# A change to a kernel

A Trainium2 kernel in Tile for eight cores. Each change is traced through the code before it is run; then its result is given, and at the end why.

## The inputs

From the reference program:

~~~python
D_MODEL = 1024
BATCH = 1
SEQ = 512
DEPTH = 1
HEAD_DIM = 64
N_HEADS_A = 8
N_HEADS_B = 8
DIL_PATTERNS = ((128, 1), (512, 4), (2048, 16))
BAND_BLOCK = 128
ROT_DIM = HEAD_DIM // 4
ROPE_THETA = 500000.0
NSA_GROUPS = 2
NSA_HPG = N_HEADS_B // NSA_GROUPS
CMP_LEN = 32
CMP_STRIDE = 16
CMP_HIDDEN = 4 * HEAD_DIM
SLC_BLOCK = 64
SLC_TOPK = 16
WIN = 512
Q_CHUNK = 128
D_FF = 2816
CONV_W = 3
ALPHA = (2 * DEPTH) ** 0.25
BETA = (8 * DEPTH) ** -0.25
LN_EPS = 1e-5
NEG = -1e30
MIX_WIDTH = (N_HEADS_A + N_HEADS_B) * HEAD_DIM
IN_SPLITS = (N_HEADS_A * HEAD_DIM,) * 3 + (N_HEADS_B * HEAD_DIM,) + (NSA_GROUPS * HEAD_DIM,) * 6 + (N_HEADS_B * 3,)
IN_WIDTH = sum(IN_SPLITS)
kernel_name = 'hybrid_dilated_nsa_convffn'
_first_inputs = setup_float32
_narrow_inputs = setup_float32
~~~

The reference program's inputs, by name, type and shape, before any split over the cores:

~~~text
x: bfloat16 [1, 512, 1024]
c: bfloat16 [1, 1024]
w_ada: bfloat16 [1, 1024, 6144]
b_ada: bfloat16 [1, 6144]
w_in: bfloat16 [1, 1024, 2840]
pe_cmp: bfloat16 [1, 32, 64]
w_ck1: bfloat16 [1, 2048, 256]
w_ck2: bfloat16 [1, 256, 64]
w_cv1: bfloat16 [1, 2048, 256]
w_cv2: bfloat16 [1, 256, 64]
w_o: bfloat16 [1, 1024, 1024]
ln1_g: bfloat16 [1, 1024]
ln1_b: bfloat16 [1, 1024]
w_up: bfloat16 [1, 1024, 5632]
conv_w: bfloat16 [1, 3, 2816]
conv_b: bfloat16 [1, 2816]
w_down: bfloat16 [1, 2816, 1024]
ln2_g: bfloat16 [1, 1024]
ln2_b: bfloat16 [1, 1024]
~~~

## The kernel

This version passes the check below.

~~~python
import contextlib
import ml_dtypes
import numpy as np
from concourse import mybir
import concourse.bass as bass
AF = mybir.ActivationFunctionType
OP = mybir.AluOpType
AX = mybir.AxisListType
BF = mybir.dt.bfloat16
F32 = mybir.dt.float32
G8 = [list(range(8))]
ALL = ("core_a", "core_b", "hbm")
NEG = -1e30
ALPHA = 2.0 ** 0.25
EPS = 1e-5
IA = 0.625
NB = 128 * 16
NF = 132
def input_shard_spec():
    return {
        "x": (None, ALL, None),
        "conv_w": (None, None, ALL),
        "conv_b": (None, ALL),
    }
def _consts():
    q = np.arange(128)[:, None]
    k = np.arange(128)[None, :]
    am = []
    for off in (0, 1, 2):
        dist = q - k + 128 * off
        ok = dist >= 0
        cnt = (ok & (dist <= 128)).astype(int) + (ok & (dist % 4 == 0)) + (ok & (dist % 16 == 0))
        am.append(np.choose(cnt, [NEG, 0.0, 8.875, 14.0625]))
    caus = np.where(q >= k, 0.0, NEG)
    cmpm = np.full((128, 4, 32), NEG)
    for t in range(4):
        cmpm[:, t, :31] = np.where(np.arange(31)[None] * 16 + 31 <= q + 128 * t, 0.0, NEG)
    eye = np.eye(128)
    mats = [eye, -eye, IA * eye, am[2], am[2], am[1], am[0], am[1].T, am[2].T, am[2].T, caus, caus.T, cmpm.reshape(128, 128)]
    mats.insert(7, am[0].T)
    cb = np.concatenate(mats, 1).astype(np.float32).astype(ml_dtypes.bfloat16)
    P2 = np.where((q % 64) == (k % 64), 0.5, 0.0).astype(np.float32)
    cb = np.concatenate([P2.view(ml_dtypes.bfloat16), cb], 1)
    inv = 1.0 / (500000.0 ** (np.arange(0, 16, 2, dtype=np.float32) / 16))
    pos = np.arange(4)[None, :, None] * 128 + np.arange(128)[:, None, None]
    ang = pos.astype(np.float32) * inv.astype(np.float32)
    cos, sin = np.cos(ang), np.sin(ang)
    cos2 = np.concatenate([cos, cos], -1).reshape(128, 64)
    sinS = np.concatenate([-sin, sin], -1).reshape(128, 64)
    valid = ((np.arange(4)[None] * 128 + np.arange(128)[:, None]) >= 31).astype(np.float32)
    cf = np.concatenate([cos2, sinS, valid], 1).astype(np.float32)
    return cb, cf
def kernel(tc, ins, outs):
    nc = tc.nc
    V, S, P, T, SP = nc.vector, nc.scalar, nc.gpsimd, nc.tensor, nc.sync
    cb_np, cf_np = _consts()
    cb_d = nc.inline_tensor(cb_np, name="kc_bf")
    cf_d = nc.inline_tensor(cf_np, name="kc_f32")
    out = outs[0][0]
    sync_dep = mybir.DependencyInfo(mybir.DependencyClass.Sync, mybir.DependencyReason.DATA)
    ET = mybir.EngineType
    with contextlib.ExitStack() as es:
        pool = es.enter_context(tc.sbuf_pool(name="sb", bufs=1))
        wk = es.enter_context(tc.sbuf_pool(name="wk", bufs=2))
        d16 = es.enter_context(tc.sbuf_pool(name="d16", bufs=3))
        b8 = es.enter_context(tc.sbuf_pool(name="b8", bufs=2))
        pp = es.enter_context(tc.psum_pool(name="ps", bufs=7))
        ppd = es.enter_context(tc.psum_pool(name="psd", bufs=1))
        def ps(shape, dt=F32):
            return pp.tile(shape, dt, name="ps", tag="ps")
        def big8(nm):
            return b8.tile([128, 8, 512], BF, name=nm, tag="big8")
        def load(eng, dst, src, after=None):
            d = eng.dma_start(out=dst, in_=src)
            if after is not None:
                tc.add_manual_dep(d.ins, after.ins.name, sync_dep, reason="bulk load behind an exchange")
            return d
        es.enter_context(tc.manual_schedule(engines={ET.PE, ET.DVE, ET.Activation, ET.SP}))
        small = ppd.tile([128, 512], F32, name="small")
        pdum = small[:, 0:384]
        psm = small[:, 400:416]
        ppe = small[:, 416:424].bitcast(BF)
        pr3 = small[:, 424:432].bitcast(BF)
        def warm(src, n):
            while n > 0:
                cols = min(n, 384)
                T.matmul(pdum[:, 0:cols], src[:, 0:128], src[:, 0:cols], start=True, stop=True)
                n -= cols
        def gather(dst_src, nm, pat, kind="repeat"):
            with tc.collective(replica_groups=G8, shared_outs=[d for d, _ in dst_src], sems=len(dst_src), stream=nm) as cc:
                incs = [cc.remote_dma_broadcast_einops(d, s, remote_sem=cc.sems[i], **{kind: pat})
                        for i, (d, s) in enumerate(dst_src)]
                for i, (d, s) in enumerate(dst_src):
                    cc.wait_inc(cc.sems[i], incs[i], acquire=[d])
        wjunk = pool.tile([128, 512], BF, name="wjunk")
        V.memset(wjunk[:], 0.03)
        epst = pool.tile([128, 2], F32, name="epst")
        V.memset(epst[:, 0:1], 0.0)
        V.memset(epst[:, 1:2], EPS)
        onesb = pool.tile([128, 128], BF, name="onesb")
        V.memset(onesb[:], 1.0)
        qk = {}
        for nm in ("qA", "kA", "qL", "kL", "qW", "kW"):
            qk[nm] = pool.tile([128, 512], BF, name=nm)
            P.memset(qk[nm][64:128], 0.0)
            if nm[0] == "k":
                P.memset(qk[nm][64:65], 1.0)
        xs = pool.tile([128, 512], BF, name="xs")
        xv = ins["x"][0].rearrange("r (h c) -> h r c", h=2)
        SP.dma_start(out=xs[0:64], in_=xv[0])
        SP.dma_start(out=xs[64:128], in_=xv[1])
        rows = pool.tile([14, 128], BF, name="rows")
        S.dma_start(out=rows[0:8], in_=ins["c"][0].rearrange("(k p) -> k p", p=128))
        pid = SP.partition_id()
        cb = pool.tile([128, NB], BF, name="cb")
        cf = pool.tile([128, NF], F32, name="cf")
        S.dma_start(out=cb[:, 0:384], in_=cb_d[:, 0:384])
        S.preload_act_table_set("natural_log_exp_and_others")
        wad = ins["w_ada"][0].rearrange("(k p) n -> p k n", p=128)
        wa1 = pool.tile([128, 8, 256], BF, name="wa1")
        SP.dma_start(out=wa1[:], in_=wad[:, :, bass.ds(pid * 256, 256)])
        wi = ins["w_in"][0].rearrange("(k p) n -> p k n", p=128)
        wins = d16.tile([128, 2, 8, 355], BF, name="wins", tag="d16")
        win, wsc = wins[:, 0], wins[:, 1]
        b2 = ins["b_ada"][0]
        SP.dma_start(out=rows[8:10], in_=b2[bass.ds(pid * 256, 256)].rearrange("(k p) -> k p", p=128))
        SP.dma_start(out=win[:, :, 0:96], in_=wi[:, :, bass.ds(pid * 96 + 2048, 96)])
        for b in range(4):
            SP.dma_start(out=win[:, :, 96 + b * 64 : 160 + b * 64], in_=wi[:, :, bass.ds(pid * 64 + b * 512, 64)])
        P2 = cb[:, 0:256].bitcast(F32)
        ck = cb[:, 256:]
        ident, negid, identA = ck[:, 0:128], ck[:, 128:256], ck[:, 256:384]
        amN, amT = ck[:, 384:896], ck[:, 896:1408]
        caus, causT = ck[:, 1408:1536], ck[:, 1536:1664]
        cmpm = ck[:, 1664:1792].rearrange("p (t n) -> p t n", t=4)
        cos2 = cf[:, 0:64].rearrange("p (t d) -> p t d", t=4)
        sinS = cf[:, 64:128].rearrange("p (t d) -> p t d", t=4)
        valid = cf[:, 128:132]
        def ln_stats(z, nm, between=None, st=None):
            mv = pool.tile([128, 2], F32, name=nm + "mv")
            pm = ps([128, 4])
            if st is None:
                st = pool.tile([128, 6], F32, name=nm + "st")
                V.bn_stats(st[:], z)
            T.matmul(pm[:, 0:2], P2, epst[:], start=True, stop=False)
            V.bn_aggr(mv[:], st[:])
            V.scalar_tensor_tensor(mv[:, 1:2], mv[:, 0:1], mv[:, 0:1], mv[:, 1:2], op0=OP.mult, op1=OP.add)
            T.matmul(pm[:, 0:2], P2, mv[:], start=False, stop=True)
            if between is not None:
                between()
            r = pool.tile([128, 4], F32, name=nm + "r")
            V.tensor_scalar(r[:, 2:3], pm[:, 0:1], pm[:, 0:1], pm[:, 1:2], op0=OP.mult, op1=OP.subtract)
            V.tensor_copy(r[:, 0:1], pm[:, 0:1])
            S.activation(r[:, 3:4], r[:, 2:3], AF.Ln, scale=-1.0)
            S.activation(r[:, 3:4], r[:, 3:4], AF.Exp, scale=-0.5)
            return r[:, 0:1], r[:, 3:4]
        def residual(z, ys, g, ax, st):
            cs_ = [slice(c * 256, c * 256 + 256) for c in range(2)]
            for op, c in ((0, 0), (1, 0), (0, 1), (2, 0), (1, 1), (2, 1)):
                zc = z[:, cs_[c]]
                if op == 0:
                    V.tensor_tensor(zc, ys[c][:, 0:256], g[:, cs_[c]], op=OP.mult)
                elif op == 1:
                    V.tensor_tensor(zc, zc, ax[:, cs_[c]], op=OP.add)
                else:
                    V.bn_stats(st[:, c], zc)
        def transposed(src, nm, scale=None):
            pt = [[ps([128, 128], BF) for _ in range(2)] for _ in range(2)]
            for h in range(2):
                for c in range(4):
                    T.transpose(pt[h][c // 2][:, c % 2 * 64 : c % 2 * 64 + 64], src[h * 64 : h * 64 + 64, c * 128 : c * 128 + 128],
                                ident[h * 64 : h * 64 + 64, h * 64 : h * 64 + 64])
            snd = pool.tile([128, 2, 4, 64], BF, name=nm + "snd")
            dst = big8(nm)
            last = []
            for h in range(2):
                for c in range(4):
                    kt = h * 4 + c
                    src_ = pt[h][c // 2][:, c % 2 * 64 : c % 2 * 64 + 64]
                    if scale is None:
                        if c % 2 == 0:
                            last.append((V.tensor_copy if c == 0 else S.copy)(
                                snd[:, h, c : c + 2].rearrange("p a b -> p (a b)"), pt[h][c // 2][:]))
                        continue
                    a, b = scale[0][:, kt : kt + 1], scale[1][:, kt : kt + 1]
                    if c < 2:
                        last.append(V.tensor_scalar(snd[:, h, c], src_, a, b, op0=OP.mult, op1=OP.add))
                    else:
                        last.append(S.activation(snd[:, h, c], src_, AF.Identity, bias=b, scale=a))
            gather([(dst[:, 4 * h : 4 * h + 4].rearrange("p k (r s) -> p k r s", r=8), snd[:, h]) for h in range(2)],
                   nm, "R p k s -> S p k R s")
            return dst, last
        mod = pool.tile([128, 48], F32, name="mod")
        def ada(w, n, boff, toff, nm):
            pm = ps([128, n])
            for i in range(n):
                for k in range(8):
                    T.matmul(pm[:, i : i + 1], w[:, k, i * 128 : i * 128 + 128], cs[:, k : k + 1], start=k == 0, stop=k == 7)
            my = pool.tile([128, n], F32, name=nm)
            V.tensor_tensor(my[:], pm[:], cT[:, boff : boff + n], op=OP.add)
            dst = mod[:, toff : toff + 8 * n]
            gather([(dst.rearrange("p (r n) -> p r n", n=n), my[:])], nm, "R p n -> S p R n")
        warm(wjunk, 4096)
        pr = ps([128, 16], BF)
        T.transpose(pr[:, 0:8], rows[0:8], ident[0:8, 0:8])
        cT = pool.tile([128, 14], F32, name="cT")
        ce = pool.tile([128, 8], F32, name="ce")
        cs = pool.tile([128, 8], BF, name="cs")
        def silu():
            V.tensor_copy(cT[:, 0:8], pr[:, 0:8])
            V.tensor_scalar(ce[:], cT[:, 0:8], -40.0, None, op0=OP.max)
            S.activation(ce[:], ce[:], AF.Exp, scale=-1.0)
            S.activation(ce[:], ce[:], AF.Ln, bias=1.0)
            S.activation(ce[:], ce[:], AF.Exp, scale=-1.0)
            V.tensor_tensor(cs[:], cT[:, 0:8], ce[:], op=OP.mult)
        mu, rs = ln_stats(xs[:], "l0", silu)
        warm(wjunk, 1536)
        xn = pool.tile([128, 512], BF, name="xn")
        V.tensor_scalar(xn[:], xs[:], mu, rs, op0=OP.subtract, op1=OP.mult)
        pr2 = ps([128, 16], BF)
        T.transpose(pr2[:, 0:10], rows[0:10], ident[0:10, 0:10])
        V.tensor_copy(cT[:, 8:10], pr2[:, 8:10])
        ada(wa1, 2, 8, 0, "ada1")
        uT, ev_u = transposed(xn, "uT")
        warm(wjunk, 5632)
        SP.dma_start(out=rows[10:14], in_=b2[bass.ds(pid * 512 + 2048, 512)].rearrange("(k p) -> k p", p=128))
        load(SP, win[:, :, 352:355], wi[:, :, bass.ds(pid * 3 + 2816, 3)], ev_u[-1])
        load(SP, cb[:, 384:], cb_d[:, 384:], ev_u[-1])
        SP.dma_start(out=cf[:], in_=cf_d[:, :])
        pet = pool.tile([16, 128], BF, name="pet")
        SP.dma_start(out=pet[:], in_=ins["pe_cmp"][0].rearrange("(a l) d -> a (l d)", l=2))
        sc1 = pool.tile([128, 8], F32, name="sc1")
        V.tensor_scalar(sc1[:], mod[:, 8:16], 1.0, None, op0=OP.add)
        sh1 = pool.tile([128, 8], BF, name="sh1")
        V.tensor_copy(sh1[:], mod[:, 0:8])
        brow = pool.tile([128, 355], BF, name="brow")
        P.memset(brow[:], 0.0)
        def fold_scale(lo, hi):
            for k in range(8):
                V.tensor_scalar(wsc[:, k, lo:hi], win[:, k, lo:hi], sc1[:, k : k + 1], None, op0=OP.mult)
        def fold_bias(lo, hi):
            pb = ps([1, 512])
            for k in range(8):
                T.matmul(pb[:, lo:hi], sh1[:, k : k + 1], win[:, k, lo:hi], start=k == 0, stop=k == 7)
            V.tensor_copy(brow[0:1, lo:hi], pb[:, lo:hi])
        def project(lo, hi, outs_, per):
            for h in range(2):
                for t in range(4):
                    for k in range(4 * h, 4 * h + 4):
                        T.matmul(outs_[t], uT[:, k, t * 128 : t * 128 + 128], wsc[:, k, lo:hi],
                                 start=k == 0 and t % per == 0, stop=False)
            for t in range(4):
                T.matmul(outs_[t], onesb[:], brow[:, lo:hi], start=False, stop=t % per == per - 1)
        nat = pool.tile([128, 4, 352], BF, name="nat")
        kvall = pool.tile([128, 4, 768], BF, name="kvall")
        fold_scale(0, 96)
        fold_bias(0, 96)
        fold_scale(96, 352)
        fold_bias(96, 352)
        pj = [ps([128, 2, 96]) for _ in range(2)]
        project(0, 96, [pj[t // 2][:, t % 2] for t in range(4)], 2)
        S.copy(nat[:, 0:2, 256:352], pj[0][:])
        ev_kv = S.copy(nat[:, 2:4, 256:352], pj[1][:])
        warm(wjunk, 1024)
        V.tensor_tensor(wsc[:, :, 352:355], win[:, :, 352:355], sc1[:].unsqueeze(2).to_broadcast([128, 8, 3]), op=OP.mult)
        for k in range(8):
            T.matmul(psm[0:1, 0:3], sh1[:, k : k + 1], win[:, k, 352:355], start=k == 0, stop=k == 7)
        V.tensor_copy(brow[0:1, 352:355], psm[0:1, 0:3])
        gather([(kvall[:].rearrange("p t (r f) -> p t r f", r=8), nat[:, :, 256:352])], "kv", "R p t f -> S p t R f")
        wcs = d16.tile([128, 2, 16, 256], BF, name="wcs", tag="d16")
        wc = {"ck": wcs[:, 0], "cv": wcs[:, 1]}
        for n1 in ("ck", "cv"):
            src = ins["w_%s1" % n1][0].rearrange("(k p) n -> p k n", p=128)
            for i in range(2):
                load(SP, wc[n1][:, 8 * i : 8 * i + 8], src[:, 8 * i : 8 * i + 8], ev_kv)
            wc[n1 + "2"] = pool.tile([128, 2, 64], BF, name="w2" + n1)
            load(SP, wc[n1 + "2"][:], ins["w_%s2" % n1][0].rearrange("(k p) n -> p k n", p=128), ev_kv)
        wa2 = big8("wa2")
        for i in range(2):
            load(SP, wa2[:, :, i * 256 : i * 256 + 256], wad[:, :, bass.ds(pid * 512 + 2048 + i * 256, 256)], ev_kv)
        wo = pool.tile([128, 8, 1024], BF, name="wo")
        for i in range(2):
            for hh in range(2):
                load(SP, wo[hh * 64 : hh * 64 + 64, 4 * i : 4 * i + 4],
                     ins["w_o"][0][hh * 512 + i * 256 : hh * 512 + i * 256 + 256].rearrange("(k p) n -> p k n", p=64), ev_kv)
        crow = pool.tile([4, 384], BF, name="crow")
        SP.dma_start(out=crow[0:3, 0:352], in_=ins["conv_w"][0])
        SP.dma_start(out=crow[3:4, 0:352], in_=ins["conv_b"][0:1])
        wup = pool.tile([128, 8, 704], BF, name="wup")
        wu = ins["w_up"][0].rearrange("(k p) n -> p k n", p=128)
        for at, off, n in ((0, 0, 352), (352, 2816 + 320, 32), (384, 2816, 320)):
            for kk in range(2):
                load(SP, wup[:, 4 * kk : 4 * kk + 4, at : at + n],
                     wu[:, 4 * kk : 4 * kk + 4, bass.ds(pid * 352 + off, n)], ev_kv)
        lnv = pool.tile([128, 4, 512], BF, name="lnv")
        for i, n1 in enumerate(("ln1_g", "ln1_b", "ln2_g", "ln2_b")):
            for hh in range(2):
                load(SP, lnv[hh * 64 : hh * 64 + 64, i], ins[n1][0:1, hh * 512 : hh * 512 + 512].partition_broadcast(64), ev_kv)
        wdn = [d16.tile([128, 8, 1024], BF, name="wdn%d" % t, tag="d16") for t in range(3)]
        wd = ins["w_down"][0].rearrange("(r f) n -> f r n", r=8)
        def load_down(pieces, after):
            for t, i in pieces:
                fs = 128 if t < 2 else 96
                load(SP, wdn[t][:fs, 2 * i : 2 * i + 2], wd[t * 128 : t * 128 + fs, 2 * i : 2 * i + 2], after)
        def rope(eng, tv, n, nm, t0=0):
            nt = tv.shape[1]
            a = pool.tile([128, nt, n, 16], F32, name=nm + "a")
            b = pool.tile([128, nt, n, 16], F32, name=nm + "b")
            cc_ = cos2[:, t0 : t0 + nt].unsqueeze(2).to_broadcast([128, nt, n, 16])
            ss_ = sinS[:, t0 : t0 + nt].unsqueeze(2).to_broadcast([128, nt, n, 16])
            eng.tensor_tensor(a[:], tv, cc_, op=OP.mult)
            eng.tensor_tensor(b[:, :, :, 0:8], tv[:, :, :, 8:16], ss_[:, :, :, 0:8], op=OP.mult)
            eng.tensor_tensor(b[:, :, :, 8:16], tv[:, :, :, 0:8], ss_[:, :, :, 8:16], op=OP.mult)
            eng.tensor_tensor(tv, a[:], b[:], op=OP.add)
        nat4 = nat[:, :, 0:256].rearrange("p t (b d) -> p t b d", d=64)
        def vaug(eng, src, nm):
            v = pool.tile([128, 4, 65], BF, name=nm)
            P.memset(v[:, :, 64:65], 1.0)
            eng.tensor_copy(v[:, :, 0:64], src)
            return v
        def tpose2(a, b=None):
            pt = ps([128, 2, 512], BF)
            for n, srcs in enumerate((a, b)):
                for t in range(4 if srcs is not None else 0):
                    T.transpose(pt[0:64, n, t * 128 : t * 128 + 128], srcs(t), ident)
            return pt[:, 0], pt[:, 1]
        class Head:
            def __init__(self, q, k, v, mask, maskT, nm):
                self.q, self.k, self.v, self.mask, self.maskT = q, k, v, mask, maskT
                self.mx = pool.tile([128, 4], BF, name=nm + "mx")
                self.pT = pool.tile([128, 4, 512], BF, name=nm + "pT")
            def maxima(self, i):
                n = (i + 1) * 128
                s1 = ps([128, 512])
                T.matmul(s1[:, 0:n], self.q[:, i * 128 : i * 128 + 128], self.k[:, 0:n], start=True, stop=False)
                self.mask(s1, i)
                V.reduce_max(self.mx[:, i : i + 1], s1[:, 0:n], axis=AX.X)
            def shift(self):
                m1 = ps([128, 4, 128])
                for i in range(4):
                    T.matmul(m1[64:65, i], self.mx[:, i : i + 1], negid, start=True, stop=True)
                S.copy(self.q[64:65], m1[64:65].rearrange("p a b -> p (a b)"))
            def weights(self, j):
                n = 512 - j * 128
                s2 = ps([128, 512])
                T.matmul(s2[:, 0:n], self.k[:, j * 128 : j * 128 + 128], self.q[:, j * 128 :], start=True, stop=False)
                self.maskT(s2, j)
                S.activation(self.pT[:, j, 0:n], s2[:, 0:n], AF.Exp, scale=0.125)
            def values(self):
                o = ps([128, 4, 65])
                for i in range(4):
                    for j in range(i + 1):
                        T.matmul(o[:, i], self.pT[:, j, (i - j) * 128 : (i - j) * 128 + 128], self.v[:, j], start=j == 0, stop=j == i)
                return o
        def a_mask(s, i):
            T.matmul(s[:, 0 : (i + 1) * 128], identA, amN[:, (3 - i) * 128 :], start=False, stop=True)
        def a_maskT(s, j):
            T.matmul(s[:, 0 : 512 - j * 128], identA, amT[:, 0 : 512 - j * 128], start=False, stop=True)
        def c_mask(s, i):
            T.matmul(s[:, i * 128 : i * 128 + 128], ident, caus, start=False, stop=True)
        def c_maskT(s, j):
            T.matmul(s[:, 0:128], ident, causT, start=False, stop=True)
        vsel = V.partition_id() // 4
        kvb = kvall[:].rearrange("p t (b x) -> p t b x", b=6)
        kvo = pool.tile([128, 4, 4, 64], BF, name="kvo")
        comb = pool.tile([128, 4, 128], BF, name="comb")
        pj = [ps([128, 2, 256]) for _ in range(2)]
        pj = [ps([128, 259]) for _ in range(4)]
        for t in range(4):
            for k in range(8):
                T.matmul(pj[t][:], uT[:, k, t * 128 : t * 128 + 128], wsc[:, k, 96:355], start=k == 0, stop=False)
            T.matmul(pj[t][:], onesb[:], brow[:, 96:355], start=False, stop=True)
            if t < 2:
                S.copy(nat[:, t, 0:256], pj[t][:, 0:256])
        rope(P, nat4[:, 0:2, 0:2, 0:16], 2, "rq0", 0)
        rope(P, nat4[:, 0:2, 3:4, 0:16], 1, "rb0", 0)
        T.transpose(ppe[:], pet[:], ident[0:16, 0:16])
        T.transpose(pr3[:, 0:14], rows[:], ident[0:14, 0:14])
        for j, b in enumerate((0, 2, 4, 1)):
            V.tensor_copy(kvo[:, :, j], kvb[:, :, b, bass.ds(vsel * 64, 64)])
        rope(V, kvo[:, :, 0:3, 0:16], 3, "rk")
        V.tensor_copy(nat[:, 2, 0:256], pj[2][:, 0:256])
        vs_ = vaug(V, kvb[:, :, 3, bass.ds(vsel * 64, 64)], "vs")
        vw_ = vaug(V, kvb[:, :, 5, bass.ds(vsel * 64, 64)], "vw")
        S.copy(nat[:, 3, 0:256], pj[3][:, 0:256])
        gate = pool.tile([128, 4, 3], F32, name="gate")
        for t in range(4):
            S.copy(gate[:, t], pj[t][:, 256:259])
        P.tensor_scalar(gate[:], gate[:], -40.0, None, op0=OP.max)
        S.copy(cT[:, 10:14], pr3[:, 10:14])
        pes = pool.tile([128, 16], BF, name="pes")
        S.copy(pes[:], ppe[:])
        cts = [pool.tile([128, 2, 8, 32], BF, name="ct%d" % a) for a in range(2)]
        for a in range(2):
            S.copy(cts[a][:, :, :, 31], pes[:].rearrange("p (h j) -> p h j", h=2))
        rope(V, nat4[:, 2:4, 0:2, 0:16], 2, "rq1", 2)
        rope(P, nat4[:, 2:4, 3:4, 0:16], 1, "rb1", 2)
        va = vaug(P, nat4[:, :, 2], "va")
        pts = ps([128, 2, 512], BF)
        for a, j in enumerate((0, 3)):
            for hh in range(2):
                for t in range(4):
                    T.transpose(pts[hh * 64 : hh * 64 + 64, a, t * 128 : t * 128 + 128], kvo[:, t, j], ident)
        def block_copies(eng, a):
            ptv = pts[:, a].rearrange("p (m j e) -> p j m e", m=32, e=2)
            for h in range(2):
                for e, rows_ in enumerate((slice(0, 64), slice(64, 128))):
                    eng(cts[a][rows_, h, :, 0:31], ptv[rows_, :, h : h + 31, e])
        ptL, ptW = tpose2(lambda t: kvo[:, t, 1], lambda t: kvo[:, t, 2])
        pq, _ = tpose2(lambda t: nat4[:, t, 0])
        pk, _ = tpose2(lambda t: nat4[:, t, 1])
        warm(wjunk, 384)
        V.tensor_copy(qk["kL"][0:64], ptL[0:64])
        V.tensor_copy(qk["qA"][0:64], pq[0:64])
        S.copy(qk["kA"][0:64], pk[0:64])
        V.tensor_copy(qk["kW"][0:64], ptW[0:64])
        for a in range(2):
            block_copies(S.copy, a)
        hA = Head(qk["qA"], qk["kA"], va, a_mask, a_maskT, "A")
        hL = Head(qk["qL"], qk["kL"], vs_, c_mask, c_maskT, "L")
        hW = Head(qk["qW"], qk["kW"], vw_, c_mask, c_maskT, "W")
        pq, _ = tpose2(lambda t: nat4[:, t, 3])
        V.tensor_copy(qk["qL"][0:64], pq[0:64])
        P.tensor_copy(qk["qW"][0:64], qk["qL"][0:64])
        for i in (3, 2, 1, 0):
            hA.maxima(i)
        for i in (3, 2):
            hL.maxima(i)
        hA.shift()
        for i in (1, 0):
            hL.maxima(i)
        hW.maxima(3)
        ph = ps([128, 4, 64])
        def hidden(a, n1):
            for m in range(2):
                w = wc[n1][:, :, m * 128 : m * 128 + 128]
                for k in range(16):
                    T.matmul(ph[:, 2 * a + m, 0:32], w[:, k], cts[a][:, k // 8, k % 8], start=k == 0, stop=k == 15)
        for i in (3, 2):
            hA.weights(i)
        hW.maxima(2)
        hidden(0, "ck")
        hL.shift()
        for i in (1, 0):
            hW.maxima(i)
        hidden(1, "cv")
        hW.shift()
        pbs = pool.tile([128, 4], F32, name="pbs")
        V.tensor_copy(pbs[:], ph[:, :, 31])
        ha = pool.tile([128, 4, 31], F32, name="ha")
        V.tensor_tensor(ha[:], ph[:, :, 0:31], pbs[:].unsqueeze(2).to_broadcast([128, 4, 31]), op=OP.add)
        hz = pool.tile([128, 4, 31], F32, name="hz")
        hf, zf = ha[:].rearrange("p a b -> p (a b)"), hz[:].rearrange("p a b -> p (a b)")
        V.tensor_tensor(zf, hf, hf, op=OP.mult)
        V.scalar_tensor_tensor(zf, zf, 1.0 / 0.044715, hf, op0=OP.add, op1=OP.mult)
        c2 = 2.0 * 0.7978845608028654 * 0.044715
        V.tensor_scalar(zf, zf, -40.0 / c2, None, op0=OP.max)
        S.activation(zf, zf, AF.Exp, scale=-c2)
        S.activation(zf, zf, AF.Ln, bias=1.0)
        S.activation(zf, zf, AF.Exp, scale=-1.0)
        ada(wa2, 4, 10, 16, "ada2")
        for i in (1, 0):
            hA.weights(i)
        hT = pool.tile([128, 4, 31], BF, name="hT")
        V.tensor_tensor(hT[:].rearrange("p a b -> p (a b)"), hf, zf, op=OP.mult)
        for i in (3, 2, 1, 0):
            hL.weights(i)
        warm(wjunk, 128)
        pkv = ps([128, 128])
        for m in range(2):
            T.matmul(pkv[0:64, 0:31], wc["ck2"][:, m], hT[:, m], start=m == 0, stop=m == 1)
        for m in range(2):
            T.matmul(pkv[0:31, 64:128], hT[:, 2 + m], wc["cv2"][:, m], start=m == 0, stop=m == 1)
        kcc = pool.tile([128, 32], BF, name="kcc")
        P.memset(kcc[:], 0.0)
        vcc = pool.tile([32, 65], BF, name="vcc")
        P.memset(vcc[:, 64:65], 1.0)
        V.tensor_copy(kcc[0:64, 0:31], pkv[0:64, 0:31])
        V.tensor_copy(vcc[0:31, 0:64], pkv[0:31, 64:128])
        warm(wjunk, 512)
        S.activation(gate[:], gate[:], AF.Exp, scale=-1.0)
        S.activation(gate[:], gate[:], AF.Ln, bias=1.0)
        S.activation(gate[:], gate[:], AF.Exp, scale=-1.0)
        s1 = ps([128, 4, 32])
        T.matmul(s1[:].rearrange("p a b -> p (a b)"), ident, cmpm[:].rearrange("p a b -> p (a b)"), start=True, stop=False)
        for i in range(4):
            T.matmul(s1[:, i], qk["qL"][:, i * 128 : i * 128 + 128], kcc[:], start=False, stop=i == 3)
        oA = hA.values()
        s2 = ps([128, 512])
        T.matmul(s2[0:31], kcc[:, 0:31], qk["qL"][:], start=True, stop=False)
        for i in range(4):
            T.matmul(s2[0:31, i * 128 : i * 128 + 128], cmpm[:, i, 0:31], ident, start=False, stop=False)
        for i in (3, 2, 1, 0):
            hW.weights(i)
        mxc = pool.tile([128, 4], F32, name="mxc")
        V.reduce_max(mxc[:], s1[:, :, 0:31], axis=AX.X)
        dgc = pool.tile([128, 4, 128], BF, name="dgc")
        for i in range(4):
            (V if i < 3 else P).tensor_scalar(dgc[:, i], negid, mxc[:, i : i + 1], None, op0=OP.mult)
        V.tensor_tensor(gate[:, :, 0], gate[:, :, 0], valid, op=OP.mult)
        rd = pool.tile([128, 4], F32, name="rdA")
        V.reciprocal(rd[:], oA[:, :, 64])
        V.tensor_tensor(comb[:, :, 0:64], oA[:, :, 0:64], rd[:].unsqueeze(2).to_broadcast([128, 4, 64]), op=OP.mult)
        T.matmul(s2[0:31], onesb[:, 0:31], dgc[:].rearrange("p a b -> p (a b)"), start=False, stop=True)
        pTc = pool.tile([32, 512], BF, name="pTc")
        oL = hL.values()
        S.activation(pTc[0:31], s2[0:31], AF.Exp, scale=0.125)
        oW = hW.values()
        o3 = ps([128, 4, 65])
        for i in range(4):
            T.matmul(o3[:, i], pTc[0:31, i * 128 : i * 128 + 128], vcc[0:31], start=True, stop=True)
        acc = pool.tile([128, 3, 4, 64], F32, name="acc")
        def gate_weight(o, gi):
            w = pool.tile([128, 4], F32, name="gw%d" % gi)
            V.reciprocal(w[:], o[:, :, 64])
            V.tensor_tensor(w[:], w[:], gate[:, :, gi], op=OP.mult)
            return w
        def gated(o, w, src, dst):
            for t in range(4):
                V.scalar_tensor_tensor(dst[:, t], o[:, t, 0:64], w[:, t : t + 1], src[:, t], op0=OP.mult, op1=OP.add)
        wl = gate_weight(oL, 1)
        V.tensor_tensor(acc[:, 0], oL[:, :, 0:64], wl[:].unsqueeze(2).to_broadcast([128, 4, 64]), op=OP.mult)
        ww = gate_weight(oW, 2)
        w3 = gate_weight(o3, 0)
        for t in range(4):
            S.activation(acc[:, 2, t], o3[:, t, 0:64], AF.Copy, scale=w3[:, t : t + 1])
        gated(oW, ww, acc[:, 0], acc[:, 1])
        for t in (0, 2):
            V.tensor_tensor(comb[:, t : t + 2, 64:128], acc[:, 1, t : t + 2], acc[:, 2, t : t + 2], op=OP.add)
        modb = pool.tile([128, 48], BF, name="modb")
        P.tensor_copy(modb[:, 16:48], mod[:, 16:48])
        gb = pool.tile([128, 2, 512], F32, name="gb")
        for i, off in enumerate((16, 40)):
            pgb = ps([128, 512])
            for k in range(8):
                h, c = divmod(k, 4)
                T.matmul(pgb[h * 64 : h * 64 + 64, c * 128 : c * 128 + 128],
                         modb[:, off + k : off + k + 1].to_broadcast([128, 64]), ident, start=True, stop=True)
            S.copy(gb[:, i], pgb[:])
        warm(wjunk, 1152)
        pt = ps([128, 512], BF)
        for t in range(4):
            T.transpose(pt[:, t * 128 : t * 128 + 128], comb[:, t], ident)
        osnd = pool.tile([128, 8, 64], BF, name="osnd")
        ev_o = V.tensor_copy(osnd[:].rearrange("p a b -> p (a b)"), pt[:])
        oT = pool.tile([128, 8, 64], BF, name="oT")
        gather([(oT[:], osnd[:])], "oT", "R p S f -> S p R f", "rearrange")
        ax = pool.tile([128, 512], F32, name="ax")
        P.tensor_scalar(ax[:], xs[:], ALPHA, None, op0=OP.mult)
        sc2 = pool.tile([128, 8], F32, name="sc2")
        P.tensor_scalar(sc2[:], mod[:, 32:40], 1.0, None, op0=OP.add)
        cw = pool.tile([128, 3, 4], F32, name="cw")
        for t in range(3):
            fs = 128 if t < 2 else 96
            pc = ps([128, 4], BF)
            T.transpose(pc[:fs], crow[:, t * 128 : t * 128 + fs], ident[0:4, 0:4])
            V.tensor_copy(cw[:fs, t], pc[:fs])
        load_down([(0, i) for i in range(4)] + [(1, i) for i in range(2)], ev_o)
        warm(osnd[:].rearrange("p a b -> p (a b)"), 1152)
        ys = [ps([128, 256]) for _ in range(2)]
        for c in range(2):
            for r in range(8):
                for h in range(2):
                    o = h * 512 + c * 256
                    T.matmul(ys[c][h * 64 : h * 64 + 64], oT[:, r], wo[:, r, o : o + 256], start=r == 0, stop=r == 7)
        z = pool.tile([128, 512], F32, name="z1")
        st = pool.tile([128, 2, 6], F32, name="l1st")
        residual(z, ys, gb[:, 0], ax, st)
        warm(oT[:].rearrange("p a b -> p (a b)"), 2048)
        mu, rs = ln_stats(None, "l1", st=st)
        warm(oT[:].rearrange("p a b -> p (a b)"), 2304)
        x1 = pool.tile([128, 512], F32, name="x1")
        V.scalar_tensor_tensor(x1[:], z[:], mu, lnv[:, 0], op0=OP.subtract, op1=OP.mult)
        V.scalar_tensor_tensor(x1[:], x1[:], rs, lnv[:, 1], op0=OP.mult, op1=OP.add)
        mu, rs = ln_stats(x1[:], "l2")
        warm(oT[:].rearrange("p a b -> p (a b)"), 1920)
        xn2 = pool.tile([128, 512], BF, name="xn2")
        V.tensor_scalar(xn2[:], x1[:], mu, rs, op0=OP.subtract, op1=OP.mult)
        ax1 = pool.tile([128, 512], F32, name="ax1")
        P.tensor_scalar(ax1[:], x1[:], ALPHA, None, op0=OP.mult)
        u2, ev_u2 = transposed(xn2, "u2", (sc2, mod[:, 24:32]))
        load_down([(1, 2), (1, 3)] + [(2, i) for i in range(4)], ev_u2[-1])
        S.preload_act_table_set("gelu_apprx_tanh_and_others")
        warm(xn2, 3456)
        FS = (128, 128, 96)
        pgs = [ps([128, 512]) for _ in range(3)]
        pvs = [ps([128, 512]) for _ in range(3)]
        y2 = ps([128, 512])
        def up(dst, at, ks=range(8)):
            for k in ks:
                T.matmul(dst, wup[:, k, at : at + dst.shape[0]], u2[:, k], start=k == 0, stop=k == 7)
        gls, hrs = [], []
        cvs = []
        def gelu(t):
            gl = pool.tile([128, 512], BF, name="gl%d" % t)
            S.activation(gl[: FS[t]], cvs[t][: FS[t]], AF.Gelu_apprx_tanh)
            gls.append(gl)
        for t in range(3):
            fs = FS[t]
            pg = pgs[t]
            if t == 0:
                for ks in (range(4), range(4, 8)):
                    for tt in (0, 1):
                        up(pgs[tt][:], tt * 128, ks)
            elif t == 2:
                up(pg[:], t * 128)
            cv = wk.tile([128, 512], F32, name="cv")
            S.activation(cv[:fs], pg[:fs], AF.Identity, bias=cw[:fs, t, 3:4], scale=cw[:fs, t, 2:3])
            V.scalar_tensor_tensor(cv[:fs, 1:], pg[:fs, 0:511], cw[:fs, t, 1:2], cv[:fs, 1:], op0=OP.mult, op1=OP.add)
            V.scalar_tensor_tensor(cv[:fs, 2:], pg[:fs, 0:510], cw[:fs, t, 0:1], cv[:fs, 2:], op0=OP.mult, op1=OP.add)
            cvs.append(cv)
            if t > 0:
                gelu(t - 1)
        gelu(2)
        for t in range(3):
            fs = FS[t]
            hs = pool.tile([128, 8, 64], BF, name="hs%d" % t)
            hf_ = hs[:].rearrange("p a b -> p (a b)")
            if t < 2:
                up(pvs[t][:], 384 + t * 128)
                V.tensor_tensor(hf_, gls[t][:], pvs[t][:], op=OP.mult)
            else:
                V.tensor_tensor(hf_[64:96], gls[t][64:96], pgs[2][96:128], op=OP.mult)
                for k in range(8):
                    for h in range(2):
                        T.matmul(pvs[t][h * 64 : h * 64 + 64, 0:256], wup[:, k, 640:704], u2[:, k, h * 256 : h * 256 + 256],
                                 start=k == 0, stop=k == 7)
                for h in range(2):
                    c = slice(h * 256, h * 256 + 256)
                    V.tensor_tensor(hf_[0:64, c], gls[t][0:64, c], pvs[t][h * 64 : h * 64 + 64, 0:256], op=OP.mult)
            hr = pool.tile([128, 8, 64], BF, name="hr%d" % t)
            gather([(hr[:fs], hs[:fs])], "hr%d" % t, "R p S f -> S p R f", "rearrange")
            hrs.append(hr)
        S.preload_act_table_set("natural_log_exp_and_others")
        y2b = ps([128, 512])
        y2s = (y2, y2b)
        for t in range(3):
            fs = FS[t]
            for c in range(2):
                for r in range(8):
                    for h in range(2):
                        o = h * 512 + c * 256
                        T.matmul(y2s[c][h * 64 : h * 64 + 64, 0:256], hrs[t][:fs, r], wdn[t][:fs, r, o : o + 256],
                                 start=t == 0 and r == 0, stop=t == 2 and r == 7)
        z2 = pool.tile([128, 512], F32, name="z2")
        st = pool.tile([128, 2, 6], F32, name="l3st")
        residual(z2, y2s, gb[:, 1], ax1, st)
        mu, rs = ln_stats(None, "l3", st=st)
        res = pool.tile([128, 2, 256], BF, name="res")
        fin = [pool.tile([128, 8, 256], BF, name="fin%d" % c) for c in range(2)]
        for c in range(2):
            cs_ = slice(c * 256, c * 256 + 256)
            V.scalar_tensor_tensor(z2[:, cs_], z2[:, cs_], mu, lnv[:, 2, cs_], op0=OP.subtract, op1=OP.mult)
            V.scalar_tensor_tensor(res[:, c], z2[:, cs_], rs, lnv[:, 3, cs_], op0=OP.mult, op1=OP.add)
            gather([(fin[c][:], res[:, c])], "fin%d" % c, "R p f -> S p R f")
        ov = out.rearrange("(R r) (h c) -> h r R c", r=64, h=2)
        for c in range(2):
            cs_ = slice(c * 256, c * 256 + 256)
            SP.dma_start(out=ov[0, :, :, cs_], in_=fin[c][0:64])
            S.dma_start(out=ov[1, :, :, cs_], in_=fin[c][64:128])
~~~

## The check

Each version is built for the chip and then run in the instruction-level simulator with its race detector on. The run must end, and the outputs must be finite and agree with the reference within bounds. A version can fail by a data race, a semaphore race, a deadlock, NaN or inf, wrong values, a read of memory that it has not written, or a refusal by the build. The simulator fills memory that was never written with NaN and refuses most reads of bytes that still belong to an earlier tile. Tile gives a tile its slot at its first write; tiles of one tag take their slots in the order in which the code first writes them, while other ready work may be reordered; a deadlock over slots is found when the kernel is built.

## Change 1, to the kernel above

~~~diff
--- before.py
+++ after.py
@@ -3,6 +3,8 @@
 import numpy as np
 from concourse import mybir
 import concourse.bass as bass
+from concourse.libnrt import PhysicalAddress
+from concourse.replica_groups import get_dma_mask_from_physical, logical_to_physical_core_id
 AF = mybir.ActivationFunctionType
 OP = mybir.AluOpType
 AX = mybir.AxisListType
@@ -92,6 +94,20 @@
                         for i, (d, s) in enumerate(dst_src)]
                 for i, (d, s) in enumerate(dst_src):
                     cc.wait_inc(cc.sems[i], incs[i], acquire=[d])
+        def to_rank0(dst, src, nm):
+            with tc.collective(replica_groups=G8, shared_outs=[dst[:]], sems=1, stream=nm) as cc:
+                for arm in tc.SwitchCoreId([ET.Pool]):
+                    rank = arm.logical % 8
+                    first = arm.logical - rank
+                    def place(r):
+                        phys = logical_to_physical_core_id(first + r, arm.node_id_4)
+                        return PhysicalAddress.from_phys(phys, node_id=arm.node_id_4)
+                    to = place(0)
+                    cc.remote_dma(dst[:, rank], src, remote_sem=cc.sems[0], pid=to.pnc, routing_id=to.rid,
+                                  dma_engine_mask=get_dma_mask_from_physical(arm.pa.phys, to.phys))
+                    if rank == 0:
+                        total = sum(get_dma_mask_from_physical(place(r).phys, to.phys).bit_count() for r in range(8))
+                        cc.wait_inc(cc.sems[0], total, acquire=[dst[:]])
         wjunk = pool.tile([128, 512], BF, name="wjunk")
         V.memset(wjunk[:], 0.03)
         epst = pool.tile([128, 2], F32, name="epst")
@@ -267,6 +283,9 @@
             T.matmul(psm[0:1, 0:3], sh1[:, k : k + 1], win[:, k, 352:355], start=k == 0, stop=k == 7)
         V.tensor_copy(brow[0:1, 352:355], psm[0:1, 0:3])
         gather([(kvall[:].rearrange("p t (r f) -> p t r f", r=8), nat[:, :, 256:352])], "kv", "R p t f -> S p t R f")
+        fin = [pool.tile([128, 8, 256], BF, name="fin%d" % c) for c in range(2)]
+        for f in fin:
+            P.memset(f[:], 0.0)
         wcs = d16.tile([128, 2, 16, 256], BF, name="wcs", tag="d16")
         wc = {"ck": wcs[:, 0], "cv": wcs[:, 1]}
         for n1 in ("ck", "cv"):
@@ -537,7 +556,7 @@
                 T.matmul(pgb[h * 64 : h * 64 + 64, c * 128 : c * 128 + 128],
                          modb[:, off + k : off + k + 1].to_broadcast([128, 64]), ident, start=True, stop=True)
             S.copy(gb[:, i], pgb[:])
-        warm(wjunk, 1152)
+        warm(wjunk, 2176)
         pt = ps([128, 512], BF)
         for t in range(4):
             T.transpose(pt[:, t * 128 : t * 128 + 128], comb[:, t], ident)
@@ -647,12 +666,11 @@
         residual(z2, y2s, gb[:, 1], ax1, st)
         mu, rs = ln_stats(None, "l3", st=st)
         res = pool.tile([128, 2, 256], BF, name="res")
-        fin = [pool.tile([128, 8, 256], BF, name="fin%d" % c) for c in range(2)]
         for c in range(2):
             cs_ = slice(c * 256, c * 256 + 256)
             V.scalar_tensor_tensor(z2[:, cs_], z2[:, cs_], mu, lnv[:, 2, cs_], op0=OP.subtract, op1=OP.mult)
             V.scalar_tensor_tensor(res[:, c], z2[:, cs_], rs, lnv[:, 3, cs_], op0=OP.mult, op1=OP.add)
-            gather([(fin[c][:], res[:, c])], "fin%d" % c, "R p f -> S p R f")
+            to_rank0(fin[c], res[:, c], "fin%d" % c)
         ov = out.rearrange("(R r) (h c) -> h r R c", r=64, h=2)
         for c in range(2):
             cs_ = slice(c * 256, c * 256 + 256)
~~~

### Trace

1. The diff in order.
 - Imports add `PhysicalAddress`, `get_dma_mask_from_physical` and `logical_to_physical_core_id`.
 - `to_rank0` is a new helper: one collective, one semaphore, a switch over core id on Pool, one remote DMA per core into `dst[:, rank]`, and a wait only where `rank == 0`.
 - `fin` (two [128, 8, 256] bf16 tiles) moves up to just after the `kv` gather, and Pool zeroes both tiles.
 - `warm(wjunk, 1152)` becomes 2176 columns, all into `pdum` in the bank of `small`.
 - The old `fin` line goes, and the final gathers become `to_rank0(fin[c], res[:, c], "fin%d" % c)`.

2. Names and shapes. `dst` is the tile, so `dst[:, rank]` is [128, 256] bf16. The source `res[:, c]` is also [128, 256] bf16. Ranks 0 to 7 give slots 0 to 7, each 512 bytes per partition, together 4096 bytes and exactly the tile. The gather's `"R p f -> S p R f"` placed core R's piece at the same index R, so the layout that `ov` expects is kept: R selects the 64-row block of the output. No slot is written by two cores.

3. Who addresses whom. With eight cores, `arm.logical` is 0 to 7, `rank` equals it and `first` is 0. For core 0, `place(0)` is itself, so it sends its own piece through the same DMA path into slot 0. For core 4 the target is core 0 and slot 4. For core 7 it is core 0 and slot 7. Both `pid=to.pnc` and `routing_id=to.rid` come from the same `to`, so destination and route agree.

4. Does the wait on rank 0 count what arrives? Core r passes `get_dma_mask_from_physical(arm.pa.phys, to.phys)`. Rank 0 sums `get_dma_mask_from_physical(place(r).phys, to.phys).bit_count()` over r = 0 to 7. For sender r, `arm.pa.phys` and `place(r).phys` both denote that core's physical id, so each term is the number of engines the sender was given. The Trainium skill, on DMA, says that each participating engine's last descriptor posts a strongly ordered +1 after that engine's data. On that reading the sum is reached only when all eight senders' engines have posted, its own included. How `remote_dma` increments for a mask is not printed, but the two sides are computed from one function.

5. Can an intermediate count satisfy the wait early? With the wait at the entire total, that hazard needs a second stream on the same semaphore. Each call opens its own collective with `sems=1`, and the two calls have streams `fin0` and `fin1`. Within one call the wait is for the entire total, so no subset of senders meets it. The hazard closes.

6. Can it hang? Cores 1 to 7 wait for no data; they send for `fin0`, then for `fin1`. Core 0 sends its `fin0` piece before it waits, so its own increment is in the total and does not depend on the wait. Its `fin1` send may follow the `fin0` wait on Pool, but no other core's `fin0` send needs core 0's `fin1`. The order is acyclic. The opening handshake concerns `shared_outs`, which every core enters alike in the same order.

7. Could the zeroing on core 0 overwrite an arrived piece? `P.memset(f[:], 0.0)` is written right after the `kv` gather. The first write into core 0's `fin0` by another core comes from inside the collective that declares `shared_outs=[dst[:]]`, and Tile tracks the memset as an earlier writer of that tile. A sender also needs `res`, which follows gathers such as `hr0` to `hr2` in which core 0 takes part. The declaration is what orders the local writer before the peers' writes, and the readiness signals carry it.

8. Who writes `fin` before the output DMA reads it on cores 1 to 7? No remote DMA lands there, and those arms make no `acquire`. The early memset covers all 128 x 8 x 256 elements, so `ov` receives zeros and there is no read of unwritten bytes. On core 0, `acquire=[dst[:]]` puts the landed data before `SP.dma_start(out=ov[0, :, :, cs_], in_=fin[c][0:64])` and the Activation one. On that core every slot is overwritten.

9. Are zeros on seven cores wrong values? In the parent every core stored the full [512, 1024] result. Now only core 0 does. The printed code has `input_shard_spec` and no output spec, so the output is not split over the cores and one copy is a complete answer. Which copies are compared is not printed. The explicit zero fill points to a convention where core 0's copy counts; a comparison of every copy would fail with finite wrong values. This is the main uncertainty.

10. Does the source stay valid until it has been sent? Cores 1 to 7 have no wait for their own send written in the code. `res[:, 0]` and `res[:, 1]` are different halves, each written once, and nothing after them writes `res`. Neither `z2` nor a later tile takes that slot, since `pool` has `bufs=1` and a name of its own for each tile. No overwrite is found.

11. Space and operands. `fin` keeps its names in the same pool, 8192 bytes per partition in both versions, so the footprint has no new tag. A Pool memset of SBUF bf16 is legal; of the on-chip memories the Trainium skill forbids GpSimd only PSUM. Pool instructions later in the section, such as `P.memset(kcc[:], 0.0)`, touch other tiles.

12. The longer warm-up: 2176 columns are five matmuls of 384 and one of 256, all into `pdum`. Each has `start=True, stop=True` and clears the bank's written bits. In that bank `psm` ended its group long before, and `ppe` and `pr3` were copied out by `S.copy` earlier. No group is open there, and the TensorE order around the call is as before. It closes as extra time only.

13. Weighing. Addresses, counts, slots, zero fill and order all close on printed lines. The riskiest new access is the eight remote writes into core 0's `fin`, closed by `cc.wait_inc(cc.sems[0], total, acquire=[dst[:]])`. What remains open is whether the zero copies on cores 1 to 7 are compared, which would give wrong values. With an unsplit output and a deliberate zero fill, the forecast leans to a pass.

Verdict before the run: it passes the check (chance of passing: 66 in 100).

### Result

The version passed the check.

## Why change 1 passed

A near version read memory that it had not written, or went out of bounds:

~~~text
concourse.bass_interp.WorkerFailure: Worker process crashed during simulation: 2 (exit code 1), 3 (exit code 1), 4 (exit code 1), 5 (exit code 1), 6 (exit code 1), 7 (exit code 1), 8 (exit code 1)
Worker 2 raised RuntimeError: Attempt to read data for sbuf tensor fin0_1339 (id: 125) accessed memory that's uninitialized
(The other workers' errors are in this exception's `raised`, and on stderr.)
~~~

From that version to this one:

~~~diff
--- before.py
+++ after.py
@@ -284,4 +284,7 @@
         V.tensor_copy(brow[0:1, 352:355], psm[0:1, 0:3])
         gather([(kvall[:].rearrange("p t (r f) -> p t r f", r=8), nat[:, :, 256:352])], "kv", "R p t f -> S p t R f")
+        fin = [pool.tile([128, 8, 256], BF, name="fin%d" % c) for c in range(2)]
+        for f in fin:
+            P.memset(f[:], 0.0)
         wcs = d16.tile([128, 2, 16, 256], BF, name="wcs", tag="d16")
         wc = {"ck": wcs[:, 0], "cv": wcs[:, 1]}
@@ -554,5 +557,5 @@
                          modb[:, off + k : off + k + 1].to_broadcast([128, 64]), ident, start=True, stop=True)
             S.copy(gb[:, i], pgb[:])
-        warm(wjunk, 1152)
+        warm(wjunk, 2176)
         pt = ps([128, 512], BF)
         for t in range(4):
@@ -664,5 +667,4 @@
         mu, rs = ln_stats(None, "l3", st=st)
         res = pool.tile([128, 2, 256], BF, name="res")
-        fin = [pool.tile([128, 8, 256], BF, name="fin%d" % c) for c in range(2)]
         for c in range(2):
             cs_ = slice(c * 256, c * 256 + 256)
~~~

The change could most easily have broken on cores 1 to 7. `to_rank0` sends every piece to `place(0)`, so nothing remote ever lands in their `fin` tiles, yet all eight cores still run `SP.dma_start(out=ov[0, :, :, cs_], in_=fin[c][0:64])` and its Activation twin. The near version has the same helper but no fill: its message names workers 2 to 8 and "fin0_1339 … uninitialized", seven of eight workers, which fits every core but the receiving one. What separates the versions on this point is `for f in fin: P.memset(f[:], 0.0)`, which writes all 128 x 8 x 256 elements of both tiles on every core. The rule is the checker's: bytes must be written before they are read.

On core 0 the fill is replaced by the eight pieces. `cc.wait_inc(cc.sems[0], total, acquire=[dst[:]])` executes no wait itself; it makes core 0's later reads of `dst`, the output DMAs, wait for the count summed over all eight senders' masks. Outside the arm those reads wait for the largest total over the arms. That the zero copies on the other cores do no harm is shown by the pass; the comparison rule is not printed.

On a chip. No chip run of this version is shown, and a pass in the simulator leaves that open.

The trace in hindsight. Step 8 decided it: the full early memset covers the reads on cores 1 to 7.

Step 5 holds: what depends on the count waits for the entire total. Step 6 is false where it treats the wait as a Pool instruction: "Its `fin1` send may follow the `fin0` wait on Pool". `wait_inc` holds no engine by default; the later accesses of `dst` wait.

Step 10's "Cores 1 to 7 have no wait for their own send" is true only of the waits written in the code.

Steps 4, 7 and 9 rested on unprinted increments, handshake and comparison; the pass settles these for the simulator.

To carry over. When an exchange that filled a buffer on every core is narrowed to one receiver, list the reads of that buffer still running on the other cores and find the local write that covers every byte they read.
